# A change to a kernel

A Trainium2 kernel in raw Bass. Each change is traced through the code before it is run; then its result is given, and at the end why.

## The inputs

From the reference program:

~~~python
D_MODEL = 1024
BATCH = 1
SEQ = 256
DEPTH = 1
CONV_WIDTH = 512
CONV_KERNEL = 3
N_HEADS = 8
HEAD_DIM = 64
ATTN_WIDTH = N_HEADS * HEAD_DIM
MOBA_BLOCK = 256
MOBA_TOPK = 3
QUERY_CHUNK = 32
N_GROUPS = 4
EXPERTS_PER_GROUP = 8
N_EXPERTS = N_GROUPS * EXPERTS_PER_GROUP
EXPERT_TOPK = 2
D_EXPERT = 256
LN_EPS = 1e-5
IN_COLS = 3 * CONV_WIDTH + 3 * ATTN_WIDTH + 2 * D_MODEL
SPLITS = [CONV_WIDTH, 2 * CONV_WIDTH, 3 * CONV_WIDTH,
          3 * CONV_WIDTH + ATTN_WIDTH, 3 * CONV_WIDTH + 2 * ATTN_WIDTH,
          3 * CONV_WIDTH + 3 * ATTN_WIDTH, 3 * CONV_WIDTH + 3 * ATTN_WIDTH + D_MODEL]
kernel_name = 'hybrid_conv_moba_hmoe'
_drawn_inputs = setup_inputs
def setup_inputs(seed: int = 0) -> dict:
    key = jax.random.key(seed)
    ks = jax.random.split(key, 16)
    beta = (8.0 * DEPTH) ** -0.25
    nrm = lambda k, shape, sc: jax.random.normal(k, shape, jnp.float32) * sc
    ones = lambda n: jnp.ones((n,), jnp.float32)
    col_scale = jnp.concatenate([
        ones(CONV_WIDTH), ones(CONV_WIDTH), beta * ones(CONV_WIDTH),
        ones(ATTN_WIDTH), ones(ATTN_WIDTH), beta * ones(ATTN_WIDTH), ones(2 * D_MODEL)])
    return {
        'x': nrm(ks[0], (BATCH, SEQ, D_MODEL), 1.0),
        'w_in': nrm(ks[1], (DEPTH, D_MODEL, IN_COLS), D_MODEL ** -0.5) * col_scale,
        'conv_w': nrm(ks[2], (DEPTH, CONV_KERNEL, CONV_WIDTH), CONV_KERNEL ** -0.5),
        'w_out_conv': nrm(ks[3], (DEPTH, CONV_WIDTH, D_MODEL), beta * CONV_WIDTH ** -0.5),
        'w_out_attn': nrm(ks[4], (DEPTH, ATTN_WIDTH, D_MODEL), beta * ATTN_WIDTH ** -0.5),
        'w_o': nrm(ks[5], (DEPTH, D_MODEL, D_MODEL), beta * D_MODEL ** -0.5),
        'ln1_g': 1.0 + nrm(ks[6], (DEPTH, D_MODEL), 0.02),
        'ln1_b': nrm(ks[7], (DEPTH, D_MODEL), 0.02),
        'w_router_group': nrm(ks[8], (DEPTH, D_MODEL, N_GROUPS), D_MODEL ** -0.5),
        'w_router_expert': nrm(ks[9], (DEPTH, D_MODEL, N_EXPERTS), D_MODEL ** -0.5),
        'w_gate': nrm(ks[10], (DEPTH, N_EXPERTS, D_MODEL, D_EXPERT), beta * D_MODEL ** -0.5),
        'w_up': nrm(ks[11], (DEPTH, N_EXPERTS, D_MODEL, D_EXPERT), beta * D_MODEL ** -0.5),
        'w_down': nrm(ks[12], (DEPTH, N_EXPERTS, D_EXPERT, D_MODEL), beta * D_EXPERT ** -0.5),
        'ln2_g': 1.0 + nrm(ks[13], (DEPTH, D_MODEL), 0.02),
        'ln2_b': nrm(ks[14], (DEPTH, D_MODEL), 0.02),
    }
def setup_inputs(seed=0):
    import zlib
    import numpy as np
    out = dict(_drawn_inputs(seed))
    spreads = {}
    factors = {'ln1_b': 2.755, 'ln2_g': 7.51, 'ln2_b': 7.873, 'ln1_g': 2.675}
    for name, (base, spread) in spreads.items():
        noise = np.random.default_rng([zlib.crc32(name.encode()), seed]).standard_normal(out[name].shape)
        drawn = base * np.exp(spread * noise) if base else spread * noise
        out[name] = __import__('jax').numpy.asarray(drawn.astype(out[name].dtype))
    for name, factor in factors.items():
        out[name] = (out[name] * factor).astype(out[name].dtype)
    return out
~~~

## The kernel

This version passes the check below. Parts that the changes do not touch are left out, as marked.

~~~python
import numpy as np
import concourse.bass as bass
from concourse import mybir
from contextlib import ExitStack
F32 = mybir.dt.float32
F32R = mybir.dt.float32r
BF16 = mybir.dt.bfloat16
I32 = mybir.dt.int32
ALU = mybir.AluOpType
ACT = mybir.ActivationFunctionType
AX = mybir.AxisListType
P = 128
SEQ, DM = 256, 1024
TT = SEQ // P
KC = DM // P
CW, AW = 512, 512
CC = CW // P
NH, HD = 8, 64
NG, EPG, DE = 4, 8, 256
NE = NG * EPG
FC = DE // P
QE = 4
NQ = NE // QE
SLOTS = P // QE
NL = NG + NE
EPS = 1e-5
ALPHA = 2.0 ** 0.25
SCALE = HD ** -0.5
MASKED = -1e30
MAX_ROUNDS = NQ + TT * SEQ // SLOTS
N_CONSTS = 11
N_SMALL = 16 * 7
FAR = 1000000
COL_B, COL_C, COL_X, COL_Q, COL_K, COL_V = (CW * i for i in range(6))
COL_GA = 3 * CW + 3 * AW
COL_GB = COL_GA + DM
GRP = 2 * P
NRAW, NSPL = 2, 4
HALF = 512
X1_PARTS = TT
Y_PIECES = ((4, 0, HALF), (5, HALF, HALF + HALF // 2), (6, HALF + HALF // 2, DM))
NY = len(Y_PIECES)
WARM_X, WARM_UNIT, WARM_NORM = 4, 8, 4
WARM_ROUND = 4, 3
WARM_LAST = 2, 4, 6
WARM_ROUTE = 9
KHALF = KC // 2
KPARTS = ((0, 2), (2, KHALF), (KHALF, KC))
XG_BANK = 4, 7, 5
NK = len(KPARTS)
def hybrid_block(nc, x, w_in, conv_w, w_out_conv, w_out_attn, w_o, ln1_g, ln1_b,
# ... lines 52 to 56 left out
    wa_v = w_out_attn[0, :, :].rearrange("(j p) d -> p j d", p=P)
    wo_v = w_o[0, :, :].rearrange("(j p) d -> p j d", p=P)
    convw_v = conv_w[0, :, :].rearrange("i (j p) -> p j i", p=P)
    gcol_v = ln1_g[0, :].rearrange("(p k) -> p k", k=KC)
    bcol_v = ln1_b[0, :].rearrange("(p k) -> p k", k=KC)
    wrg_v = w_router_group[0, :, :].rearrange("(p k) g -> p k g", k=KC)
    wre_v = w_router_expert[0, :, :].rearrange("(p k) e -> p k e", k=KC)
    wg_v = w_gate[0, :, :, :].rearrange("e (p k) f -> p e k f", k=KC)
    wu_v = w_up[0, :, :, :].rearrange("e (p k) f -> p e k f", k=KC)
    wd_v = w_down[0, :, :, :].rearrange("e (p j) d -> p e j d", j=FC)
    ctx = ExitStack()
    with ctx:
        def sb(name, shape, dt=F32, where=ctx):
            return where.enter_context(nc.sbuf_tensor(name, shape, dt))
        def sem(name):
            return ctx.enter_context(nc.semaphore(name))
        x1_scope = ExitStack()
        x1 = sb("x1", [P, TT, DM], where=x1_scope)
        x1_scope.close()
        dn_x_scope = ExitStack()
        dn_x = sb("dn_x", [P, FC, DM], where=dn_x_scope)
        dn_x_scope.close()
        x1n = sb("x1n", [P, TT, DM])
        pick = sb("pick", [P, TT, QE, SLOTS])
        rank = sb("rank", [P, TT, NE])
        ident = sb("ident", [P, P])
        gcol = sb("gcol", [P, KC])
        bcol = sb("bcol", [P, KC])
        slot_id = sb("slot_id", [P, SLOTS])
        half_neg = sb("half_neg", [P, TT])
        stats = sb("stats", [P, TT, 2, 6])
        moments = sb("moments", [P, TT, 2])
        rstd = sb("rstd", [P, TT])
        rs = sb("rs", [P, 5, TT])
        bounds = sb("bounds", [P, 16], I32)
        quad_of = sb("quad_of", [P, MAX_ROUNDS + 1], I32)
        comb = sb("comb", [P, TT, NE])
        gu0 = sb("gu0", [P, QE, 2, KC, DE])
        dn_scope = ExitStack()
        qT = sb("qT", [P, CC, SEQ], where=dn_scope)
        kT = sb("kT", [P, CC, SEQ], where=dn_scope)
        vv = sb("vv", [P, TT, AW], where=dn_scope)
        dist = sb("dist", [P, 3, P], where=dn_scope)
        sc = sb("sc", [P, 2, 3, P], where=dn_scope)
        pT = sb("pT", [P, 2, 3, P], where=dn_scope)
        nmax = sb("nmax", [P, 2, 2], where=dn_scope)
        rsum = sb("rsum", [P, 2, 2], where=dn_scope)
        rinv = sb("rinv", [P, 2, 2], where=dn_scope)
        cc_t = sb("cc_t", [P, 2, SEQ], where=dn_scope)
        u_t = sb("u_t", [P, 2, 2 + SEQ], where=dn_scope)
        cv_t = sb("cv_t", [P, 2, SEQ], where=dn_scope)
        z_t = sb("z_t", [P, SEQ], where=dn_scope)
        dn_scope.close()
        dn = sb("dn", [P, QE, FC, DM])
        mix_scope = ExitStack()
        xh = sb("xh", [P, KC, SEQ], F32R, mix_scope)
        xl = sb("xl", [P, KC, SEQ], F32R, mix_scope)
        raw = sb("raw", [P, NRAW, KC * GRP], where=mix_scope)
        wh = sb("wh", [P, NSPL, KC * P], F32R, mix_scope)
        wl = sb("wl", [P, NSPL, KC * P], F32R, mix_scope)
        mix_scope.close()
# ... lines 118 to 122 left out
        dn_z_scope = ExitStack()
        dn_z = sb("dn_z", [P, FC, DM], where=dn_z_scope)
        dn_z_scope.close()
        lng = sb("lng", [P, DM])
        lnb = sb("lnb", [P, DM])
        o_scope = ExitStack()
        oh = sb("oh", [P, CC, SEQ], F32R, o_scope)
# ... lines 130 to 134 left out
        dn_o_scope = ExitStack()
        dn_o = sb("dn_o", [P, FC, DM], where=dn_o_scope)
        dn_o_scope.close()
        ln_row = sb("ln_row", [P, 2, DM])
        y_scope = ExitStack()
        yh = sb("yh", [P, 2, SEQ], F32R, y_scope)
# ... lines 141 to 191 left out
        before = sb("before", [P, P], BF16, route_scope)
# ... lines 193 to 204 left out
        bank = [ctx.enter_context(nc.psum_tensor(f"bank{i}", [P, HALF], F32)) for i in range(8)]
        gu = [gu0, gu1]
        dn_early = [dn_z, dn_o, dn_x, dn_r]
        NE_EARLY = len(dn_early)
        result = gu0[:, 0, 0, :, :].rearrange("p k c -> p (k c)").rearrange("p (t d) -> p t d", t=TT)
# ... lines 210 to 226 left out
        ln2_done = sem("ln2_done")
# ... lines 228 to 256 left out
        sums_zeroed = sem("sums_zeroed")
        seeded = sem("seeded")
        sig_done = sem("sig_done")
        y_done = sem("y_done")
        yh_done = sem("yh_done")
        yl_done = sem("yl_done")
        dve_link = sem("dve_link")
        nmax_done = sem("nmax_done")
        moment_done = sem("moment_done")
        rstd_done = sem("rstd_done")
        z_sb = [sem(f"z_sb{t}") for t in range(TT)]
        neg_mean_done = sem("neg_mean_done")
        x1p_done = sem("x1p_done")
        acc_done = sem("acc_done")
        wrb_done = sem("wrb_done")
        bias_ps = sem("bias_ps")
        bias_read = sem("bias_read")
        x1_done = sem("x1_done")
        x1T_ps = sem("x1T_ps")
        parts_ps = sem("parts_ps")
        lT_done = sem("lT_done")
        logit_ps = sem("logit_ps")
        gexp_in = sem("gexp_in")
        gexp_done = sem("gexp_done")
        routed = sem("routed")
        rank_ps = sem("rank_ps")
        rank_read = sem("rank_read")
        rounds_done = sem("rounds_done")
        y_link = sem("y_link")
        rstd2_done = sem("rstd2_done")
        scaled_done = sem("scaled_done")
        centred_done = sem("centred_done")
        diag_done = sem("diag_done")
        normed_ps = [sem(f"normed_ps{t}") for t in range(TT)]
        result_done = [[sem(f"result_done{t}{h}") for h in range(2)] for t in range(TT)]
        round_link = sem("round_link")
        bank_free = {b: sem(f"bank_free{b}") for b in (4, 5, 6, 7)}
        y_taken = [sem(f"y_taken{i}") for i in range(NY)]
        pick_done = sem("pick_done")
        xg_ps = sem("xg_ps")
        xg_a = sem("xg_a")
        xg_v = sem("xg_v")
        put_ps = sem("put_ps")
        put_done = sem("put_done")
        gate_ps = [sem(f"gate_ps{i}") for i in range(2)]
        gu_ps = sem("gu_ps")
        pickw_done = sem("pickw_done")
        sg_done = sem("sg_done")
        hT_ps = sem("hT_ps")
        hT_done = sem("hT_done")
        y_ps = sem("y_ps")
        added = sem("added")
        phase_a = ([("q", 0), ("q", 1), ("k", 0), ("k", 1), ("v", 0), ("v", 1)]
                   + [(n, c) for c in range(CC // 2) for n in ("cc", "cx", "cb")])
        lead = [("ga", 0), ("gb", 0), ("ca", 0)]
        NA = len(phase_a)
        PB = NA + len(lead)
        JP = KC // 2
        START = {"q": COL_Q, "k": COL_K, "v": COL_V, "cc": COL_C, "cx": COL_X, "cb": COL_B,
                 "ga": COL_GA, "gb": COL_GB}
        sequence = (phase_a + lead
                    + [x for j in range(JP - 1) for x in (("ga", j + 1), ("gb", j + 1), ("ca", j + 1), ("wo", j))]
                    + [("wo", JP - 1)])
        UNITS = 2 * len(sequence)
        U0 = 2 * PB
        UPJ = 8
        APART_AT = P // 2
        AHEAD = NSPL - 2
        UA = 12
        LAST_PROBS = UA + 3 * CC
        assert UPJ % NSPL == 0 and UNITS == U0 + UPJ * (JP - 1) + 2
        def unit(n):
            return sequence[n // 2][0], 2 * sequence[n // 2][1] + n % 2
        def evacuated(n):
            mine = ("q", "k", "v", "cc")
            on_act = unit(n)[0] in mine
            return on_act, sum((unit(m)[0] in mine) == on_act for m in range(n + 1))
        block = ctx.enter_context(nc.Block())
        @block.sync
        def _(sp):
            def load_pair(slot, kind, idx, first=False):
                s = raw_in[slot]
                dst = raw[:, slot, :].rearrange("p (k c) -> p k c", k=KC)
                if kind in START:
                    for i, k in enumerate((0, KC // 2)):
                        sp.dma_start(dst[:, k:k + KC // 2, :],
                                     win_v[:, k:k + KC // 2, bass.ds(idx * GRP + START[kind], GRP)]
                                     ).then_inc(first_in[i] if first else s, 16)
                elif kind == "ca":
                    sp.dma_start(dst[:, 0:CC, :], wc_v[:, :, bass.ds(idx * GRP, GRP)]).then_inc(s, 16)
# ... lines 347 to 352 left out
            def load_gu(h, q, experts=range(QE), parts=range(2)):
                for c in parts:
                    for e in experts:
                        sp.dma_start(gu[h][:, e, c, :, :],
                                     (wg_v, wu_v)[c][:, bass.ds(q * QE + e, 1), :, :]).then_inc(gu_in[h], 16)
            def load_dn_one(q, e):
                sp.dma_start(dn[:, bass.ds(e, 1), :, :],
                             wd_v[:, bass.ds(q * QE + e, 1), :, :]).then_inc(dn_in[q % 2], 16)
            def load_dn(q):
                for e in range(QE):
                    load_dn_one(q, e)
            def load_dn_cols(i, q):
                _, lo, hi = Y_PIECES[i]
                if i == 0:
                    for j in range(FC):
                        sp.dma_start(dn[:, :, j, lo:hi],
                                     wd_v[:, q * QE:(q + 1) * QE, j, lo:hi]).then_inc(dn_left_in[j], 16)
                    sp.dma_start(dn[:, :, 0, hi:DM],
                                 wd_v[:, q * QE:(q + 1) * QE, 0, hi:DM]).then_inc(dn_first_rows_in, 16)
                else:
                    sp.dma_start(dn[:, :, 1, lo:hi],
                                 wd_v[:, q * QE:(q + 1) * QE, 1, lo:hi]).then_inc(dn_cols_in[i], 16)
            def load_last_gu(c):
                for e in range(QE):
                    for i in range(2 if c and e == QE - 1 else 1):
                        ks = slice(i * KHALF, (i + 1) * KHALF) if c and e == QE - 1 else slice(0, KC)
                        sp.dma_start(gu[(NQ - 1) % 2][:, e, c, ks, :],
                                     (wg_v, wu_v)[c][:, (NQ - 1) * QE + e, ks, :]
                                     ).then_inc(last_up_end if i else last_gu_in[c][e], 16)
# ... lines 382 to 405 left out
            def load_dn_early(i, rows=slice(0, FC)):
                sp.dma_start(dn_early[i][:, rows, :], wd_v[:, QE + i, rows, :]).then_inc(dn_early_in, 16)
# ... lines 408 to 427 left out
            def through(q):
                return sp.value_load(bounds[0:1, bass.ds(q, 1)], min_val=1, max_val=MAX_ROUNDS)
# ... lines 430 to 436 left out
            load_gu(0, 2, parts=[1])
            sp.wait_ge(y_ps, NY * over)
            load_dn(2)
            sp.wait_ge(gu_ps, through(2))
            load_gu(1, 3, parts=[0])
            sp.wait_ge(y_ps, NY * through(2))
            for i, v in enumerate((ln1_g, ln1_b)):
                sp.dma_start(ln_row[0:1, i, :], v[0:1, :]).then_inc(ln_in, 16)
            load_gu(1, 3, parts=[1])
            sp.wait_ge(y_ps, NY * through(3))
            load_dn(3)
            for q in range(4, NQ - 1):
                sp.wait_ge(gu_ps, through(q - 1))
                load_gu(q % 2, q)
                sp.wait_ge(y_ps, NY * through(q))
                load_dn(q)
            sp.wait_ge(gu_ps, through(NQ - 2))
            for c in range(2):
                load_last_gu(c)
            sp.wait_ge(y_ps, NY * through(NQ - 1))
            for i in range(NY):
                load_dn_cols(i, NQ - 1)
            for t, h in ((0, 1), (0, 0), (1, 1)):
                cols = slice(h * HALF, (h + 1) * HALF)
                sp.wait_ge(result_done[t][h], 1)
                sp.dma_start(out_v[:, t, cols], result[:, t, cols]).then_inc(out_done, 16)
            sp.wait_ge(out_done, 16 * 2 * TT)
        @block.gpsimd
        def _(pool):
            linked = [0]
            def link(ins):
                linked[0] += 1
                ins.then_inc(pool_link, 1)
                pool.wait_ge(pool_link, linked[0])
            def const(ins):
                ins.then_inc(consts, 1)
            link(pool.memset(ident[:, :], 0.0))
            pool.affine_select(out=ident[:, :], in_=ident[:, :], compare_op=ALU.not_equal, fill=1.0,
# ... lines 475 to 493 left out
            const(pool.iota(round_id[:, :], pattern=[[1, MAX_ROUNDS + 1]], base=0, channel_multiplier=0,
                            allow_small_or_imprecise_dtypes=True))
            const(pool.memset(half_neg[:, :], -0.5))
            for dst, src in ((convw[:, :, 0], convw_v[:, :, 0]), (convw[:, :, 1], convw_v[:, :, 1]),
                             (convw[:, :, 2], convw_v[:, :, 2]), (gcol[:, :], gcol_v), (bcol[:, :], bcol_v),
                             (wrg[:, :, :], wrg_v), (wre[:, :, :], wre_v)):
                pool.dma_start(dst, src, allow_slow_non_contiguous=True).then_inc(small_in, 16)
            pool.wait_ge(consts, N_CONSTS)
            for t in range(TT):
                pool.wait_ge(moment_done, t + 1)
                pool.tensor_tensor(rstd[:, t:t + 1], moments[:, t, 1:2], half_neg[:, 0:1],
                                   ALU.pow).then_inc(rstd_done, 1)
            pool.wait_ge(ln_in, 32)
            link(pool.tensor_scalar(ln_row[0:1, :, :], ln_row[0:1, :, :], ALPHA, None, ALU.mult))
            pool.partition_broadcast(lng[:, :], ln_row[0:1, 0, :]).then_inc(ln_row_done, 1)
            pool.partition_broadcast(lnb[:, :], ln_row[0:1, 1, :]).then_inc(ln_row_done, 1)
            pool.wait_ge(ln_row_done, 2)
            by_chunk = [v[:, :].rearrange("q (p k) -> q k p", k=KC) for v in (lng, lnb)]
            pool.wait_ge(rounds_done, 1)
            pool.wait_ge(y_ps, 2 * pool.value_load(bounds[0:1, 4:5], min_val=1, max_val=MAX_ROUNDS))
            for t in range(TT):
                into = x1n[:, t, :].rearrange("q (p k) -> q k p", k=KC)
                link(pool.tensor_tensor(into, x1p[:, t, :, :], by_chunk[0], ALU.mult))
                pool.tensor_tensor(into, into, by_chunk[1], ALU.add).then_inc(x1_done, 1)
            pool.wait_ge(x1_done, X1_PARTS)
            for i, v in enumerate((ln2_g, ln2_b)):
                pool.dma_start(ln_row[0:1, i, :], v[0:1, :]).then_inc(ln2_in, 16)
            pool.wait_ge(ln2_in, 32)
            for i, v in enumerate((lng, lnb)):
                pool.partition_broadcast(v[:, :], ln_row[0:1, i, :]).then_inc(ln2_done, 1)
            for t in range(TT):
                pool.wait_ge(moment_done, TT + t + 1)
                pool.tensor_tensor(rstd[:, t:t + 1], moments[:, t, 1:2], half_neg[:, 0:1],
                                   ALU.pow).then_inc(rstd2_done, 1)
        @block.scalar
        def _(act):
            def high(n, j=None):
                pair, s, more = n // 2, n % NSPL, 0 if j is None else j
                if n % 2 == 0:
                    act.wait_ge(raw_in[pair % NRAW], more * 16 * UPJ // NRAW
                                + 32 * (pair // NRAW + (pair % NRAW > 0)))
                if n >= NSPL:
                    by_pair = n % 2 == 0 and unit(n - NSPL)[0] == "v"
                    act.wait_ge(unit_done, more * UPJ + n - NSPL + 1 + by_pair)
                act.activation(wh[:, s, :].rearrange("p (k c) -> p k c", k=KC),
                               raw[:, pair % NRAW, :].rearrange("p (k c) -> p k c", k=KC)
                               [:, :, n % 2 * P:(n % 2 + 1) * P], ACT.Copy).then_inc(hi_done, 1)
            def attention(i):
                c = i // 3
                if i % 3 == 0 and 1 <= c <= CC:
                    for j in range(2):
                        act.wait_ge(pT_ps, 2 * (c - 1) + j + 1)
                        if c >= 2:
                            act.wait_ge(pv_ps, c - 1)
                        act.activation(pT[:, j, :, :],
                                       bank[2 + j][:, 0:3 * P].rearrange("p (b q) -> p b q", b=3),
                                       ACT.Copy).then_inc(pT_done, 1)
                if i % 3 == 0 and c < CC:
                    for j in range(2):
                        act.wait_ge(nmax_done, 2 * c + j + 1)
                        act.activation(sc[:, j, 0, :], sc[:, j, 0, :], ACT.Exp, bias=nmax[:, j, 0:1],
                                       accum_out=rsum[:, j, 0:1])
                        act.activation(sc[:, j, 1:3, :], sc[:, j, 1:3, :], ACT.Exp,
                                       bias=nmax[:, j, 1:2], accum_out=rsum[:, j, 1:2]
                                       ).then_inc(exp_done, 1)
# ... lines 559 to 562 left out
            def x_high(b):
                act.wait_ge(xT_ps, b + 1)
                act.activation(xh[:, 2 * b:2 * b + 2, :],
                               bank[b][:, :].rearrange("p (k s) -> p k s", k=2),
                               ACT.Copy).then_inc(xh_done, 1)
            def gates(done, halves=range(2)):
                for m in halves:
                    act.wait_ge(unit_done, done + m + 1)
                    act.activation(sig[:, m, :], bank[4 + m][:, :], ACT.Sigmoid).then_inc(sig_done, 1)
            for n in range(2):
                for h in range(2):
# ... lines 574 to 577 left out
                    ks = slice(h * KC // 2, (h + 1) * KC // 2)
                    ins = act.activation(wh[:, n, :].rearrange("p (k c) -> p k c", k=KC)[:, ks, :],
                                         raw[:, 0, :].rearrange("p (k c) -> p k c", k=KC)
                                         [:, ks, n * P:(n + 1) * P], ACT.Copy)
                    ins.then_inc(hi_done if h else first_hi, 1)
            for n in range(2, NSPL):
                high(n)
# ... lines 585 to 613 left out
            def y_high(j, m):
                act.wait_ge(y_done, 2 * j + m + 1)
                act.wait_ge(unit_done, UPJ * j + U0 + m - 1)
                act.activation(yh[:, m, :], yt[:, m, :], ACT.Copy).then_inc(yh_done, 1)
# ... lines 618 to 643 left out
            for t in range(TT):
                act.wait_ge(z_sb[t], 2)
                act.activation(x1p[:, t, :, :], x1[:, t, :].rearrange("q (p k) -> q k p", k=KC), ACT.Identity,
                               scale=rstd[:, t:t + 1], bias=neg_mean[:, t:t + 1]).then_inc(x1p_done, 1)
            def take_gathered(n):
                for i in range(NK - 1):
                    act.wait_ge(xg_ps, NK * n - (NK - 1) + i)
                    lo = KPARTS[i][0]
                    for k in range(*KPARTS[i]):
                        act.activation(xg[:, k, :], bank[XG_BANK[i]][:, (k - lo) * P:(k - lo + 1) * P], ACT.Identity,
                                       scale=gcol[:, k:k + 1], bias=bcol[:, k:k + 1]).then_inc(xg_a, 1)
            def compute(n):
# ... lines 656 to 663 left out
                for i in (0, 2):
                    b, lo, hi = Y_PIECES[i]
                    act.wait_ge(y_ps, NY * n - (NY - 1) + i)
                    act.activation(ys[:, lo:hi], bank[b][:, 0:hi - lo], ACT.Copy).then_inc(y_taken[i], 1)
            act.wait_ge(gexp_in, 1)
            act.activation(e_out, e_in, ACT.Exp).then_inc(gexp_done, 1)
# ... lines 670 to 677 left out
            for t in range(TT):
                act.wait_ge(rstd2_done, t + 1)
                act.activation(by_rstd[:, t, :], ident[:, :], ACT.Copy, scale=rstd[:, t:t + 1]).then_inc(diag_done, 1)
                if t == 0:
                    act.wait_ge(diag_done, 1)
                    act.activation(by_mean[:, 0, :], by_rstd[:, 0, :], ACT.Copy,
                                   scale=moments[:, 0, 0:1]).then_inc(diag_done, 1)
            for t, b in enumerate((4, 7)):
                act.wait_ge(normed_ps[t], 1)
                act.activation(result[:, t, 0:HALF], bank[b][:, :], ACT.Copy).then_inc(result_done[t][0], 1)
            act.wait_ge(result_done[1][0], 1)
            act.dma_start(out_v[:, 1, 0:HALF], result[:, 1, 0:HALF]).then_inc(out_done, 16)
        @block.vector
        def _(dve):
            linked = [0]
            def link(ins):
                linked[0] += 1
                ins.then_inc(dve_link, 1)
                dve.wait_ge(dve_link, linked[0])
            def low(n, j=None):
                pair, s, more = n // 2, n % NSPL, 0 if j is None else j
                dve.wait_ge(hi_done, more * UPJ + n + 1)
                dve.tensor_tensor(wl[:, s, :].rearrange("p (k c) -> p k c", k=KC),
                                  raw[:, pair % NRAW, :].rearrange("p (k c) -> p k c", k=KC)
                                  [:, :, n % 2 * P:(n % 2 + 1) * P],
                                  wh[:, s, :].bitcast(F32).rearrange("p (k c) -> p k c", k=KC),
                                  ALU.subtract).then_inc(lo_done, 1)
            def attention(i):
                c = i // 3
                if i % 3 == 0 and c < CC:
                    for j in range(2):
# ... lines 709 to 711 left out
                        dve.scalar_tensor_tensor(
                            sc[:, j, :, :], dist[:, :, :], float(2.0 ** (-8.0 * (2 * c + j + 1) / NH)),
                            bank[j][:, 0:3 * P].rearrange("p (b k) -> p b k", b=3),
                            ALU.mult, ALU.add).then_inc(score_sb, 1)
                    for j in range(2):
                        dve.wait_ge(score_sb, 2 * c + j + 1)
# ... lines 718 to 720 left out
                if i % 3 == 1 and c < CC:
                    dve.wait_ge(exp_done, 2 * c + 2)
                    link(dve.reciprocal(rinv[:, :, :], rsum[:, :, :]))
                    for j in range(2):
                        dve.tensor_scalar(sc[:, j, 0, :], sc[:, j, 0, :], rinv[:, j, 0:1], None, ALU.mult)
                        dve.tensor_scalar(sc[:, j, 1:3, :], sc[:, j, 1:3, :], rinv[:, j, 1:2], None,
                                          ALU.mult).then_inc(prob_done, 1)
                if i % 3 == 2 and 1 <= c <= CC:
                    dve.wait_ge(oh_done, c)
# ... lines 730 to 733 left out
            def x_low(b):
                dve.wait_ge(xh_done, b + 1)
                dve.tensor_tensor(xl[:, 2 * b:2 * b + 2, :],
                                  bank[b][:, :].rearrange("p (k s) -> p k s", k=2),
                                  xh[:, 2 * b:2 * b + 2, :].bitcast(F32),
                                  ALU.subtract).then_inc(xl_done, 1)
            for n in range(2):
                for h in range(2):
# ... lines 742 to 746 left out
                    ins = dve.tensor_tensor(wl[:, n, :].rearrange("p (k c) -> p k c", k=KC)[:, ks, :],
# ... lines 748 to 750 left out
                                            ALU.subtract)
                    ins.then_inc(lo_done if h else first_lo, 1)
            for n in range(2, NSPL):
                low(n)
            def scale_router():
                dve.wait_ge(consts, N_CONSTS)
                dve.wait_ge(small_in, N_SMALL)
                dve.tensor_tensor(both[:, :], ident[:, 0:NL], ident[:, APART_AT:APART_AT + NL], ALU.add)
                for v, cols in ((wrg, slice(0, NG)), (wre, slice(NG, NL))):
                    for w, o in ((gcol, 0), (bcol, NL)):
                        ins = dve.tensor_tensor(wr[:, :, o + cols.start:o + cols.stop], v[:, :, :],
                                                w[:, :].unsqueeze(2).to_broadcast([P, KC, cols.stop - cols.start]),
                                                ALU.mult)
                link(ins)
                dve.tensor_reduce(rsum_b[:, :], wr[:, :, :].rearrange("p k c -> p c k"), AX.X,
                                  ALU.add).then_inc(wrb_done, 1)
            for n in range(U0):
                kind, c = unit(n)
# ... lines 769 to 774 left out
                if kind == "cx":
                    dve.wait_ge(unit_done, n + 1)
                    dve.wait_ge(evac_a, evacuated(n - 2)[1])
                    dve.tensor_tensor(u[:, 2:], src, cc_t[:, c % 2, :], ALU.mult).then_inc(evac_v, 1)
                if kind == "cb":
                    dve.wait_ge(unit_done, n + 1)
                    dve.tensor_tensor(z_t[:, :], src, cv, ALU.mult).then_inc(evac_v, 1)
                    dve.wait_ge(evac_v, evacuated(n)[1])
                    dve.engine_nop().then_inc(z_done, 1)
                    if UA <= n < U0 - 2:
                        attention(n - UA)
                if kind == "cx":
                    dve.wait_ge(evac_v, evacuated(n)[1])
                    link(dve.tensor_scalar(cv, u[:, 2:], convw[:, c, 2:3], None, ALU.mult))
                    link(dve.scalar_tensor_tensor(cv, u[:, 1:1 + SEQ], convw[:, c, 1:2], cv,
                                                  ALU.mult, ALU.add))
                    link(dve.scalar_tensor_tensor(cv, u[:, 0:SEQ], convw[:, c, 0:1], cv,
                                                  ALU.mult, ALU.add))
                if n + NSPL < U0 + AHEAD:
                    low(n + NSPL)
                if kind == "cb":
                    dve.wait_ge(zh_done, c + 1)
                    dve.tensor_tensor(zl[:, c, :], z_t[:, :], zh[:, c, :].bitcast(F32),
                                      ALU.subtract).then_inc(zl_done, 1)
                    dve.wait_ge(zl_done, c + 1)
            def y_chunk(j, m, done):
                dve.wait_ge(unit_done, done + m + 1)
                dve.wait_ge(sig_done, 2 * j + m + 1)
                dve.tensor_tensor(sig[:, m, :], sig[:, m, :], bank[6 + m][:, :],
                                  ALU.mult).then_inc(y_link, 1)
                dve.wait_ge(y_link, 2 * j + m + 1)
                dve.tensor_tensor(yt[:, m, :], sig[:, m, 0:SEQ], sig[:, m, SEQ:2 * SEQ],
                                  ALU.add).then_inc(y_done, 1)
            def y_low(j, m):
                dve.wait_ge(yh_done, 2 * j + m + 1)
                dve.tensor_tensor(yl[:, m, :], yt[:, m, :], yh[:, m, :].bitcast(F32),
                                  ALU.subtract).then_inc(yl_done, 1)
            for m in range(2):
                y_chunk(0, m, U0 - 2)
            with dve.Fori(0, JP - 1) as j:
                for i in range(UPJ):
                    low(U0 + i + AHEAD, j)
                    if i < 2:
                        y_low(j, i)
                    if i >= 6:
                        y_chunk(j + 1, i - 6, UPJ * j + U0 + 4)
            for m in range(2):
                y_low(JP - 1, m)
            def variance(t):
                link(dve.bn_aggr(moments[:, t, :], stats[:, t, :, :]))
                dve.tensor_scalar(moments[:, t, 1:2], moments[:, t, 1:2], EPS, None,
                                  ALU.add).then_inc(moment_done, 1)
            dve.wait_ge(bias_ps, 1)
            dve.tensor_copy(rsum_b[:, :], bank[4][:, 0:2 * NL]).then_inc(bias_read, 1)
            for t in range(TT):
                dve.wait_ge(z_sb[t], 1)
                dve.bn_stats(stats[:, t, 0, :], x1[:, t, 0:HALF])
                dve.wait_ge(z_sb[t], 2)
                link(dve.bn_stats(stats[:, t, 1, :], x1[:, t, HALF:DM]))
                variance(t)
            dve.wait_ge(x1T_ps, 4)
            dve.tensor_copy(x1T[:, KC // 2:KC, P:2 * P],
                            bank[7][:, :].rearrange("p (k s) -> p k s", s=P)).then_inc(bank_free[7], 1)
            dve.wait_ge(rstd_done, 2)
            dve.scalar_tensor_tensor(neg_mean[:, :], moments[:, :, 0], -1.0, rstd[:, :],
                                     ALU.mult, ALU.mult).then_inc(neg_mean_done, 1)
            def take_parts(t):
                dve.wait_ge(parts_ps, t + 1)
                dve.tensor_copy(lT[:, t, :], bank[4 + t][:, 0:P]).then_inc(lT_done, 1)
            take_parts(0)
            dve.wait_ge(neg_mean_done, 1)
            dve.wait_ge(bias_read, 1)
            for t in range(TT):
                ins = dve.scalar_tensor_tensor(offs[:, t, :], rsum_b[:, 0:NL], neg_mean[:, t:t + 1],
                                               rsum_b[:, NL:2 * NL], ALU.mult, ALU.add)
            take_parts(1)
            link(ins)
            def over(v, n):
                return v.unsqueeze(2).to_broadcast([P, TT, n])
            def first_max(v, key, n, top, eq, hot, scratch, op=ALU.is_equal):
                link(dve.tensor_reduce(top, v, AX.X, ALU.max))
                for t in range(TT):
                    ins = dve.scalar_tensor_tensor(eq[:, t, :], v[:, t, :], top[:, t:t + 1], key,
                                                   ALU.is_ge, ALU.mult)
                link(ins)
                link(dve.tensor_reduce(scratch, eq, AX.X, ALU.max))
                link(dve.tensor_tensor(hot, eq, over(scratch, n), op))
# ... lines 862 to 868 left out
            for t in range(TT):
                ins = dve.scalar_tensor_tensor(logit[:, t, :], bank[4][:, t * NL:(t + 1) * NL],
                                               rstd[:, t:t + 1], offs[:, t, :], ALU.mult, ALU.add)
            link(ins)
            first_max(gl, group_key[:, :], NG, gtop, geq, gother, tmp, ALU.not_equal)
            for t in range(TT):
                ins = dve.scalar_tensor_tensor(masked[:, t, :].rearrange("p (g e) -> p g e", g=NG),
                                               gother[:, t, :].unsqueeze(2).to_broadcast([P, NG, EPG]), MASKED,
                                               el[:, t, :].rearrange("p (g e) -> p g e", g=NG),
                                               ALU.mult, ALU.add)
            link(ins)
            for t in range(TT):
                ins = dve.max(top[:, t, :], masked[:, t, :])
# ... lines 882 to 885 left out
            link(dve.tensor_tensor(hot[:, :, :, :], expert_id[:, :].unsqueeze(1).unsqueeze(1).to_broadcast(
                [P, TT, 2, NE]), top_id[:, :, 0:2].unsqueeze(3).to_broadcast([P, TT, 2, NE]), ALU.is_equal))
            dve.tensor_tensor(chosen[:, :, :], hot1, hot2, ALU.add).then_inc(routed, 1)
            dve.tensor_tensor(e_in[:, :, 0:NG], gl, over(gtop, NG), ALU.subtract)
            dve.tensor_tensor(e_in[:, :, NG], top2, top1, ALU.subtract).then_inc(gexp_in, 1)
# ... lines 891 to 895 left out
            def pick_slots(quad):
                for t in range(TT):
                    dve.tensor_tensor(pick[:, t, :, :],
                                      slot_id[:, :].unsqueeze(1).to_broadcast([P, QE, SLOTS]),
                                      rank[:, t, bass.ds(quad * QE, QE)].unsqueeze(2).to_broadcast(
                                          [P, QE, SLOTS]), ALU.is_equal).then_inc(pick_done, 1)
# ... lines 902 to 912 left out
            link(dve.tensor_tensor(passed[0:1, :, :], round_id[0:1, :].unsqueeze(2).to_broadcast([1, n_c, NQ]),
                                   rf[:, 3, NQ:2 * NQ].unsqueeze(1).to_broadcast([1, n_c, NQ]), ALU.is_ge))
            link(dve.tensor_reduce(quad_f[0:1, :], passed[0:1, :, :], AX.X, ALU.add))
            dve.tensor_scalar(quad_of[0:1, :], quad_f[0:1, :], float(NQ - 1), None, ALU.min)
            dve.tensor_scalar(bounds[0:1, NQ + 1:NQ + 2], rf[:, 3, 2 * NQ - 1:2 * NQ], -1.0, None, ALU.add)
            dve.tensor_copy(bounds[0:1, 0:NQ + 1], rf[:, 3, NQ - 1:2 * NQ]).then_inc(rounds_done, 1)
            def take_gathered(n):
                dve.wait_ge(xg_ps, NK * n)
                for k in range(KC // 2, KC):
                    dve.tensor_scalar(xg[:, k, :], bank[5][:, k % 4 * P:(k % 4 + 1) * P],
                                      gcol[:, k:k + 1], bcol[:, k:k + 1], ALU.mult, ALU.add).then_inc(xg_v, 1)
            dve.wait_ge(gexp_done, 1)
            link(dve.tensor_reduce(gsum, e_out[:, :, 0:NG], AX.X, ALU.add))
            link(dve.scalar_tensor_tensor(w1, e_out[:, :, NG], 1.0, gsum, ALU.add, ALU.mult))
            link(dve.reciprocal(w1, w1))
            link(dve.tensor_tensor(w2, w1, e_out[:, :, NG], ALU.mult))
            dve.tensor_tensor(comb[:, :, :], hot1, over(w1, NE), ALU.mult)
            link(dve.tensor_tensor(part[:, :, :], hot2, over(w2, NE), ALU.mult))
            link(dve.tensor_tensor(comb[:, :, :], comb[:, :, :], part[:, :, :], ALU.add))
            def weigh_slots(n, quad):
                dve.wait_ge(pick_done, 2 * n)
                for t in range(TT):
                    dve.tensor_tensor(pick[:, t, :, :], pick[:, t, :, :],
                                      comb[:, t, bass.ds(quad * QE, QE)].unsqueeze(2).to_broadcast(
                                          [P, QE, SLOTS]), ALU.mult).then_inc(pickw_done, 1)
                dve.tensor_scalar(rank[:, :, bass.ds(quad * QE, QE)], rank[:, :, bass.ds(quad * QE, QE)],
                                  float(-SLOTS), None, ALU.add).then_inc(round_link, 1)
            def compute(c, coming):
                dve.wait_ge(sg_done, c + 1)
                dve.tensor_tensor(sg[:, :], sg[:, :], bank[6][:, 0:DE],
                                  ALU.mult).then_inc(round_link, 1)
                dve.wait_ge(round_link, 2 * c + 2)
                dve.wait_ge(gu_ps, c + 1)
                dve.tensor_tensor(hs[:, :], sg[:, :], bank[5][:, 0:DE],
                                  ALU.mult).then_inc(bank_free[6], 1)
                dve.wait_ge(put_ps, c + 1)
                pick_slots(coming)
            def take_y(c):
                b, lo, hi = Y_PIECES[1]
                dve.wait_ge(y_ps, NY * c + 2)
                dve.tensor_copy(ys[:, lo:hi], bank[b][:, 0:hi - lo]).then_inc(y_taken[1], 1)
            take_gathered(1)
            weigh_slots(1, 0)
            dve.wait_ge(rounds_done, 1)
            last = dve.value_load(bounds[0:1, NQ + 1:NQ + 2], min_val=NQ - 1, max_val=MAX_ROUNDS)
            with dve.Fori(0, last) as c:
                coming = dve.value_load(quad_of[0:1, bass.ds(c + 1, 1)], min_val=0, max_val=NQ - 1)
                compute(c, coming)
                take_y(c)
                take_gathered(c + 2)
                weigh_slots(c + 2, coming)
            compute(last, NQ - 1)
            first = 2 * TT + TT * NY * last
            dve.wait_ge(ln2_done, 2)
            dve.tensor_scalar(less_scaled, lng[:, 0:HALF], -1.0, None, ALU.mult)
            dve.wait_ge(added, first + 1)
            dve.bn_stats(stats[:, 0, 0, :], bank[0][:, :])
            take_y(last)
            dve.wait_ge(added, first + TT)
            dve.bn_stats(stats[:, 1, 0, :], bank[2][:, :])
            dve.tensor_tensor(scaled, bank[0][:, :], lng[:, 0:HALF], ALU.mult).then_inc(scaled_done, 1)
            for t in range(TT):
                dve.wait_ge(added, first + TT + (NY - 1) * (t + 1))
                link(dve.bn_stats(stats[:, t, 1, :], bank[2 * t + 1][:, :]))
                variance(t)
            def centre(dst, t, h):
                cols = slice(h * HALF, (h + 1) * HALF)
                return dve.scalar_tensor_tensor(dst, bank[2 * t + h][:, :], moments[:, t, 0:1], lng[:, cols],
                                                ALU.subtract, ALU.mult)
            def finish(t, h):
                cols = slice(h * HALF, (h + 1) * HALF)
                dve.scalar_tensor_tensor(result[:, t, cols], result[:, t, cols], rstd[:, t:t + 1], lnb[:, cols],
                                         ALU.mult, ALU.add).then_inc(result_done[t][h], 1)
            dve.wait_ge(moment_done, 2 * TT)
            link(centre(result[:, 0, HALF:DM], 0, 1))
            centre(centred, 1, 0).then_inc(centred_done, 1)
            dve.wait_ge(rstd2_done, TT)
            finish(0, 1)
            link(centre(result[:, 1, HALF:DM], 1, 1))
            finish(1, 1)
        @block.tensor
        def _(pe):
            def low_words(n):
                s = n % NSPL
                return (wh[:, s, :].rearrange("p (k c) -> p k c", k=KC),
                        wl[:, s, :].rearrange("p (k c) -> p k c", k=KC))
            def product(dst, n, ks, high_in, low_in):
                h, l = low_words(n)
                for i, k in enumerate(ks):
                    if n == 0 and k % 2 == 0:
                        pe.wait_ge(xl_done, k // 2 + 1)
                    if n < 2 and k % (KC // 2) == 0:
                        pe.wait_ge(lo_done if k else first_lo, n + 1)
                    for w, v in ((h, high_in), (h, low_in), (l, high_in)):
                        mm = pe.matmul(dst, w[:, k, :], v[:, i, :], start=(i == 0 and w is h and v is high_in),
                                       stop=(i == len(ks) - 1 and w is l))
                return mm
            def zero_sums():
                for b in range(2 * TT):
                    mm = pe.matmul(bank[b][:, :], zeros_b[:, :],
                                   zeros_b[:, :].unsqueeze(1).to_broadcast([P, HALF // P, P]),
                                   start=True, stop=True, skip_group_check=True)
                return mm
            def add_residual():
                for t in range(TT):
                    for h in range(2):
                        pe.matmul(bank[2 * t + h][:, :], ident[:, :], x1n[:, t, h * HALF:(h + 1) * HALF],
                                  start=False, stop=True, skip_group_check=True).then_inc(added, 1)
            def branches(n, j, m):
                pe.wait_ge(lo_done, UPJ * j + n + 1)
                if m == 0:
                    pe.wait_ge(ol_done, CC)
                    pe.wait_ge(zl_done, CC)
                product(bank[6 + m][:, 0:SEQ], n, range(CC), zh, zl)
                product(bank[6 + m][:, SEQ:2 * SEQ], n, range(CC, KC), oh, ol).then_inc(unit_done, 1)
# ... lines 1028 to 1063 left out
            def stay_warm(n, b=7):
                for _ in range(n):
                    pe.matmul(bank[b][:, 0:P], ident[:, :], ident[:, :], start=True, stop=True)
# ... lines 1067 to 1152 left out
            def transpose_tile(t):
                pe.wait_ge(z_sb[t], 2)
                for k in range(KC):
                    mm = pe.transpose(bank[4 + 2 * t + k // 4][:, (k % 4) * P:(k % 4 + 1) * P],
                                      x1[:, t, k::KC], ident[:, :])
                    if k % 4 == 3:
                        mm.then_inc(x1T_ps, 1)
            def logit_parts(t):
                for k in range(KC):
                    if t and k % KHALF == 0:
                        pe.wait_ge(bank_free[6 + k // KHALF], 1)
                    at = APART_AT * (k % 2)
                    mm = pe.matmul(bank[4 + t][at:at + NL, 0:P], wr[:, k, 0:NL], x1T[:, k, t * P:(t + 1) * P],
                                   start=False, stop=True, skip_group_check=True)
                mm.then_inc(parts_ps, 1)
            def logits(t):
                pe.wait_ge(lT_done, t + 1)
                return pe.matmul(bank[4][:, t * NL:(t + 1) * NL], lT[:, t, :], both[:, :],
                                 start=True, stop=True, skip_group_check=True)
# ... lines 1172 to 1180 left out
            logits(1).then_inc(logit_ps, 1)
            pe.wait_ge(moment_done, TT)
            zero_sums()
            stay_warm(WARM_ROUTE)
# ... lines 1185 to 1192 left out
            def gather(c, parts):
                for i in parts:
                    lo, hi = KPARTS[i]
                    for k in range(lo, hi):
                        for t in range(TT):
                            if k == 0:
                                pe.wait_ge(pick_done, 2 * c + t + 1)
                            mm = pe.matmul(bank[XG_BANK[i]][:, (k - lo) * P:(k - lo + 1) * P], x1p[:, t, k, :],
                                           pick[:, t, :, :].rearrange("p e s -> p (e s)"),
                                           start=(t == 0), stop=(t == TT - 1))
                    mm.then_inc(xg_ps, 1)
            pe.wait_ge(x1p_done, TT)
            def dn_loaded(q):
                if q == 1:
                    pe.wait_ge(dn_early_in, 16 * (NE_EARLY + 1))
                else:
                    pe.wait_ge(dn_in[q % 2], 16 * QE * ((q - q % 2) // 2 + 1 - q % 2))
            def dn_of(q, e):
                return dn_early[e] if q == 1 else dn[:, e, :, :]
            def quad(q, first, half, loads, last_quad):
                    w = gu[half]
                    end = pe.alloc_register(f"end{q}")
                    with pe.Fori(first, end) as c:
# ... lines 1216 to 1277 left out
                        def scatter(i, tiles=range(TT)):
                            _, lo, hi = Y_PIECES[i]
                            pe.wait_ge(y_taken[i], c + 1)
                            if i == 0:
                                pe.wait_ge(put_done, c + 1)
                            for t in tiles:
                                pe.matmul(bank[2 * t + lo // HALF][:, lo % HALF:lo % HALF + hi - lo],
                                          put[:, t * P:(t + 1) * P], ys[:, lo:hi], start=False, stop=True,
                                          skip_group_check=True).then_inc(added, 1)
                        if last_quad:
                            down(0, [0])
# ... lines 1289 to 1304 left out
            for q in range(NQ):
                begin = quad(q, begin, q % 2, q // 2 + 1, q == NQ - 1)
                if q == 4:
                    pe.wait_ge(x1_done, X1_PARTS)
                    add_residual()
            pe.wait_ge(ln2_done, 2)
            pe.matmul(bank[4][:, :], ident[:, :], lnb[:, 0:HALF], start=True, stop=False, skip_group_check=True)
            pe.matmul(bank[7][:, :], ident[:, :], lnb[:, 0:HALF], start=True, stop=False, skip_group_check=True)
# ... lines 1313 to 1322 left out
_INS = ['x', 'w_in', 'conv_w', 'w_out_conv', 'w_out_attn', 'w_o', 'ln1_g', 'ln1_b',
        'w_router_group', 'w_router_expert', 'w_gate', 'w_up', 'w_down', 'ln2_g', 'ln2_b']
def kernel(**inputs):
# ... lines 1326 to 1331 left out
    for name in _INS:
        a = _np.ascontiguousarray(inputs[name])
        arrays[f"in_{name}"] = a
        args.append(nc.dram_tensor(f"in_{name}", a.shape, _mybir.dt.from_np(a.dtype),
                                   kind="ExternalInput").ap())
    args.append(nc.dram_tensor("out_0", (1, SEQ, DM), _mybir.dt.float32, kind="ExternalOutput").ap())
# ... lines 1338 to 1341 left out
~~~

## The check

Each version is built for the chip and then run in the instruction-level simulator with its race detector on. The run must end, and the outputs must be finite and agree with the reference within bounds. A version can fail by a data race, a semaphore race, a deadlock, NaN or inf, wrong values, a read of memory that it has not written, or a refusal by the build. The simulator fills memory that was never written with NaN and refuses most reads of bytes that still belong to an earlier tile.

## Change 1, to the kernel above

~~~diff
--- before.py
+++ after.py
@@ -84,7 +84,7 @@
         bcol = sb("bcol", [P, KC])
         slot_id = sb("slot_id", [P, SLOTS])
         half_neg = sb("half_neg", [P, TT])
-        stats = sb("stats", [P, TT, 2, 6])
+        stats = sb("stats", [P, TT, NY, 6])
         moments = sb("moments", [P, TT, 2])
         rstd = sb("rstd", [P, TT])
         rs = sb("rs", [P, 5, TT])
@@ -284,6 +284,7 @@
         rounds_done = sem("rounds_done")
         y_link = sem("y_link")
         rstd2_done = sem("rstd2_done")
+        centre_done = sem("centre_done")
         scaled_done = sem("scaled_done")
         centred_done = sem("centred_done")
         diag_done = sem("diag_done")
@@ -521,10 +522,11 @@
             pool.wait_ge(ln2_in, 32)
             for i, v in enumerate((lng, lnb)):
                 pool.partition_broadcast(v[:, :], ln_row[0:1, i, :]).then_inc(ln2_done, 1)
-            for t in range(TT):
-                pool.wait_ge(moment_done, TT + t + 1)
-                pool.tensor_tensor(rstd[:, t:t + 1], moments[:, t, 1:2], half_neg[:, 0:1],
-                                   ALU.pow).then_inc(rstd2_done, 1)
+            pool.wait_ge(ln2_done, 2)
+            pool.wait_ge(rstd2_done, 1)
+            pool.wait_ge(centre_done, 1)
+            pool.scalar_tensor_tensor(result[:, 0, HALF:DM], result[:, 0, HALF:DM], rstd[:, 0:1], lnb[:, HALF:DM],
+                                      ALU.mult, ALU.add).then_inc(result_done[0][1], 1)
         @block.scalar
         def _(act):
             def high(n, j=None):
@@ -821,7 +823,7 @@
             for m in range(2):
                 y_low(JP - 1, m)
             def variance(t):
-                link(dve.bn_aggr(moments[:, t, :], stats[:, t, :, :]))
+                link(dve.bn_aggr(moments[:, t, :], stats[:, t, 0:2, :]))
                 dve.tensor_scalar(moments[:, t, 1:2], moments[:, t, 1:2], EPS, None,
                                   ALU.add).then_inc(moment_done, 1)
             dve.wait_ge(bias_ps, 1)
@@ -967,14 +969,19 @@
             dve.tensor_scalar(less_scaled, lng[:, 0:HALF], -1.0, None, ALU.mult)
             dve.wait_ge(added, first + 1)
             dve.bn_stats(stats[:, 0, 0, :], bank[0][:, :])
-            take_y(last)
             dve.wait_ge(added, first + TT)
             dve.bn_stats(stats[:, 1, 0, :], bank[2][:, :])
             dve.tensor_tensor(scaled, bank[0][:, :], lng[:, 0:HALF], ALU.mult).then_inc(scaled_done, 1)
-            for t in range(TT):
-                dve.wait_ge(added, first + TT + (NY - 1) * (t + 1))
-                link(dve.bn_stats(stats[:, t, 1, :], bank[2 * t + 1][:, :]))
-                variance(t)
+            take_y(last)
+            def last_sums(t):
+                for i in range(1, NY):
+                    _, lo, hi = Y_PIECES[i]
+                    dve.wait_ge(added, first + TT + (NY - 1) * t + i)
+                    ins = dve.bn_stats(stats[:, t, i, :], bank[2 * t + 1][:, lo - HALF:hi - HALF])
+                link(ins)
+                link(dve.bn_aggr(moments[:, t, :], stats[:, t, :, :]))
+                dve.tensor_scalar(rstd[:, t:t + 1], moments[:, t, 1:2], EPS, -0.5,
+                                  ALU.add, ALU.pow).then_inc(rstd2_done, 1)
             def centre(dst, t, h):
                 cols = slice(h * HALF, (h + 1) * HALF)
                 return dve.scalar_tensor_tensor(dst, bank[2 * t + h][:, :], moments[:, t, 0:1], lng[:, cols],
@@ -983,12 +990,12 @@
                 cols = slice(h * HALF, (h + 1) * HALF)
                 dve.scalar_tensor_tensor(result[:, t, cols], result[:, t, cols], rstd[:, t:t + 1], lnb[:, cols],
                                          ALU.mult, ALU.add).then_inc(result_done[t][h], 1)
-            dve.wait_ge(moment_done, 2 * TT)
-            link(centre(result[:, 0, HALF:DM], 0, 1))
+            last_sums(0)
+            centre(result[:, 0, HALF:DM], 0, 1).then_inc(centre_done, 1)
+            last_sums(1)
             centre(centred, 1, 0).then_inc(centred_done, 1)
+            link(centre(result[:, 1, HALF:DM], 1, 1))
             dve.wait_ge(rstd2_done, TT)
-            finish(0, 1)
-            link(centre(result[:, 1, HALF:DM], 1, 1))
             finish(1, 1)
         @block.tensor
         def _(pe):
~~~

### Trace

**Step 1. The hunks.**
- H1: `stats` grows from `[P, TT, 2, 6]` to `[P, TT, NY, 6]`, with NY = 3.
- H2: new semaphore `centre_done`.
- H3, Pool: the `moment_done` waits and the `ALU.pow` into `rstd` go. Waits on `ln2_done`, `rstd2_done`, `centre_done` come in, then a `scalar_tensor_tensor` on `result[:, 0, HALF:DM]` that increments `result_done[0][1]`.
- H4: `variance` aggregates `stats[:, t, 0:2, :]`.
- H5, Vector: `take_y(last)` moves below the `scaled` write. `last_sums` takes statistics of banks 1 and 3 piece by piece and writes `rstd`, incrementing `rstd2_done`.
- H6, Vector: `centre` and `finish` are reordered; `finish(0, 1)` goes.

**Step 2. Space and first-phase statistics.** `stats` goes from 2·2·6·4 = 96 bytes to 2·3·6·4 = 144 bytes per partition, which is small growth. The first phase writes indices 0 and 1 only, and `variance` now reads only 0:2, so no unwritten group is read. In the second phase, groups 0, 1, 2 of each tile are written: 0 by the two early `bn_stats`, 1 and 2 by `last_sums`. The counts are 512, 256, 256, covering all 1024 columns. Each `bn_stats` takes at most 512 elements. No missing writer.

**Step 3. Semaphore totals.** `moment_done` ends at TT = 2 instead of 4. The remaining printed waiters are Pool's first loop (1, 2) and the PE's `pe.wait_ge(moment_done, TT)`; both are met. `rstd2_done` gets 1 and 2, both from Vector in order. ACT waits for t + 1, Pool for 1, Vector for 2. `centre_done` gets one increment and has one waiter. `result_done[0][1]` had its increment in `finish(0, 1)` and now has it on Pool, once; SP waits for 1. `centred_done` still gets 1. All waits can be met.

**Step 4. Does moving `take_y(last)` deadlock?** `first` = 2·TT + TT·NY·last = 4 + 6·last. Vector waits for first + 1, then first + 2, before `y_taken[1]` is raised for the last round. PE's `scatter(i)` waits only for its own `y_taken[i]`, plus `put_done` for i = 0. The first two increments are piece 0 on tiles 0 and 1, since the old code read `bank[0]` at first + 1 and `bank[2]` at first + 2. Piece 0 is copied by ACT: `for i in (0, 2)` ends in `y_taken[i]`. No printed wait puts piece 1's copy ahead of piece 0's scatter. The exact last-quad order and `down` are partly left out. On the printed lines there is no cycle.

**Step 5. Does the earlier `scaled` write harm `ys`?** The declaration of `scaled` is left out. Before the change `scaled` could be written after `ys[:, 512:768]` was filled and before its scatter finished, so a shared address would already have been a hazard. The reversed order adds only `take_y` writing those columns afterwards. That closes against the former overlap.

**Step 6. New `rstd` writer.** `tensor_scalar(rstd[:, t:t + 1], moments[:, t, 1:2], EPS, -0.5, ALU.add, ALU.pow)` computes (var + eps)^-0.5, the same quantity as before. `moments` comes from a linked `bn_aggr`. ACT's old reads of `rstd` for `x1p` precede `x1p_done`, which PE awaits before the gathers whose `xg_ps` Vector has awaited. `finish(1, 1)` reads `rstd` behind `dve.wait_ge(rstd2_done, TT)`. The Trainium skill does not list `pow` for Vector or refuse it; nothing printed forbids it.

**Step 7. The Pool instruction.** Operands are `result`, `rstd`, `lnb`, all SBUF, so the no-PSUM rule for GpSimd is kept. `result` is ordered by `centre_done`, `rstd` by `rstd2_done`, and `lnb`, written by Pool's own broadcast, by `pool.wait_ge(ln2_done, 2)`. `result` lies in `gu0`; the last quad is 7 and uses `gu[1]`, so those bytes are idle. SP's store waits for `result_done[0][1]`. Closed.

**Step 8. Accumulated banks, trip by trip.** The old waits were first + 4 before `bank[1]` and first + 6 before `bank[3]`. Each bank 2t + 1 receives piece 1 (columns 0:256) and piece 2 (columns 256:512), so those counts require tile-major increments: +3 and +4 are tile 0's two pieces, +5 and +6 tile 1's.

The new waits are `first + TT + (NY - 1) * t + i`:
- t = 0, i = 1: +3, reads `bank[1][:, 0:256]`.
- t = 0, i = 2: +4, reads `bank[1][:, 256:512]`.
- t = 1, i = 1: +5, reads `bank[3][:, 0:256]`.
- t = 1, i = 2: +6, reads `bank[3][:, 256:512]`.

Question: at +3, can PE be writing `bank[1]`? The fourth increment belongs to the other piece of tile 0, whose matmul writes `bank[2 * t + lo // HALF]` = `bank[1]` too, on all 128 partitions. Its wait is `y_taken[2]` (or `y_taken[1]`, should the two be swapped), raised by ACT or by the earlier `take_y`, neither of which waits for the read. No semaphore from `bn_stats` goes to PE between these scatters; the next is `rstd2_done`, after both reads. So the `bn_stats` at +3 and the next scatter are unordered, in the same bank and same quadrants. The columns are disjoint if piece 1 comes first; if piece 2 comes first the bytes overlap as well.

**Step 9. Do disjoint columns excuse it?** The Trainium skill's page "PSUM — Partial Sum Buffer" says a TensorE write and a VectorE read on one bank and 32-partition quadrant at once raise a collision error even at disjoint columns, and that guards must go by bank and quadrant, not address. The same happens at +5: `bank[3][:, 0:256]` is read while the sixth scatter writes `bank[3]`. The late `take_y(last)` makes overlap likelier, since ACT can have raised `y_taken[2]` by then and PE runs both scatters back to back.

**Step 10. Other bank reads.** `centre(…, 0, 1)` reads `bank[1]` after +4 while PE writes `bank[3]`, no longer `bank[1]`. `centre(centred, 1, 0)` reads `bank[2]` after +6. `bn_stats` on `bank[0]` at +1 coincides with piece 0's write to `bank[2]`. `scaled` reads `bank[0]` when all its writes are done. These are in separate banks.

**Step 11. Weighing.** Counts, buffers and arithmetic close. The one fault is the half-bank statistics read with no order against PE's next write to that bank, first at added = first + 3 on `bank[1]`, then on `bank[3]`. The residual doubt is whether the detector judges PSUM by bank or by address, and the left-out scatter order. The forecast is a data race in the form of a PSUM bank conflict.

Verdict before the run: it fails with a data race (chance of passing: 27 in 100).

### Result

The version was refused by the build.

~~~text
ValueError: I-473: Engine Pool is invalid for TensorScalarPtr instruction. Must be DVE. A scalar_tensor_tensor runs only on the Vector engine (DVE), and the compiler refuses the program. Use nc.vector.scalar_tensor_tensor
  line 1345, in kernel: hybrid_block(nc, *args)
  line 465, in hybrid_block: @block.gpsimd
  line 528, in _: pool.scalar_tensor_tensor(result[:, 0, HALF:DM], result[:, 0, HALF:DM], rstd[:, 0:1], lnb[:, HALF:DM],
~~~

## Trying a fix

The build refuses `pool.scalar_tensor_tensor` at line 528 with I-473: as the message puts it, a scalar_tensor_tensor runs only on the Vector engine (DVE). Change 1 moved `finish(0, 1)` to Pool and kept that operation; step 7 weighed only its memory and order. A repair can keep the work on Pool in operations that Pool accepts. Two `tensor_tensor` calls do this: multiply by `rstd[:, 0:1]` broadcast over 512 columns, then add `lnb`. The product is linked, so the add cannot read it early. No other printed `pool` line has this operation. The refusal leaves step 8 untested: by the Trainium skill's PSUM page, a Vector read at first + 3 may collide with the next scatter into `bank[1]`. Both pieces of a tile are therefore awaited, at counts first + 4 and first + 6.

~~~diff
--- before.py
+++ after.py
@@ -526,6 +526,8 @@
             pool.wait_ge(rstd2_done, 1)
             pool.wait_ge(centre_done, 1)
-            pool.scalar_tensor_tensor(result[:, 0, HALF:DM], result[:, 0, HALF:DM], rstd[:, 0:1], lnb[:, HALF:DM],
-                                      ALU.mult, ALU.add).then_inc(result_done[0][1], 1)
+            link(pool.tensor_tensor(result[:, 0, HALF:DM], result[:, 0, HALF:DM],
+                                    rstd[:, 0:1].to_broadcast([P, HALF]), ALU.mult))
+            pool.tensor_tensor(result[:, 0, HALF:DM], result[:, 0, HALF:DM], lnb[:, HALF:DM],
+                               ALU.add).then_inc(result_done[0][1], 1)
         @block.scalar
         def _(act):
@@ -977,5 +979,5 @@
                 for i in range(1, NY):
                     _, lo, hi = Y_PIECES[i]
-                    dve.wait_ge(added, first + TT + (NY - 1) * t + i)
+                    dve.wait_ge(added, first + TT + (NY - 1) * (t + 1))
                     ins = dve.bn_stats(stats[:, t, i, :], bank[2 * t + 1][:, lo - HALF:hi - HALF])
                 link(ins)
~~~

Pool now uses only `tensor_tensor`, which the passing kernel already runs there, and `link` orders the product before the sum. `result_done[0][1]` still rises once. The statistics keep their pieces, but each bank is read only after both of its scatters, at the counts the passing kernel used. What remains uncertain is the two-dimensional broadcast of `rstd`, `ALU.pow` on Vector, `bn_aggr` over groups of unequal count, and the left-out place of `scaled` now that `take_y(last)` runs after it. A pass is likely. Chance of passing: 76 in 100.

The patched version was refused by the build.

~~~text
DOES NOT COMPILE: (TensorScalarPtr: I-1412)Source Kernel "kernel:"File "kernel.py",line 985 [INTERNAL_ERROR] [NCC_IXCG864] ISA check failed
 6# 0x00005561109A659B in bin/walrus_driver
[cut]
~~~

### A second try, on top of the first

I-473 is gone, so its cause was right; that refusal hid a second one. Codegen now refuses I-1412, a TensorScalarPtr at line 985, with NCC_IXCG864, an ISA check; the output is cut and names no field. The diff puts the `rstd` write at line 983, and the first patch's two added lines move it to 985: `dve.tensor_scalar(..., EPS, -0.5, ALU.add, ALU.pow)`. Step 6 let it pass. The passing kernel runs `ALU.add` with EPS in this form on Vector, and its only printed `ALU.pow` is a Pool `tensor_tensor`, so `ALU.pow` is the likely offender. The repair must get the power from an accepted instruction: Vector adds EPS and raises `moment_done`, and Pool raises to -0.5 before its finish. The piecewise statistics and Pool's finish stay.

~~~diff
--- before.py
+++ after.py
@@ -524,5 +524,9 @@
                 pool.partition_broadcast(v[:, :], ln_row[0:1, i, :]).then_inc(ln2_done, 1)
             pool.wait_ge(ln2_done, 2)
-            pool.wait_ge(rstd2_done, 1)
+            for t in range(TT):
+                pool.wait_ge(moment_done, TT + t + 1)
+                pool.tensor_tensor(rstd[:, t:t + 1], moments[:, t, 1:2], half_neg[:, 0:1],
+                                   ALU.pow).then_inc(rstd2_done, 1)
+            pool.wait_ge(rstd2_done, TT)
             pool.wait_ge(centre_done, 1)
             link(pool.tensor_tensor(result[:, 0, HALF:DM], result[:, 0, HALF:DM],
@@ -983,6 +987,6 @@
                 link(ins)
                 link(dve.bn_aggr(moments[:, t, :], stats[:, t, :, :]))
-                dve.tensor_scalar(rstd[:, t:t + 1], moments[:, t, 1:2], EPS, -0.5,
-                                  ALU.add, ALU.pow).then_inc(rstd2_done, 1)
+                dve.tensor_scalar(moments[:, t, 1:2], moments[:, t, 1:2], EPS, None,
+                                  ALU.add).then_inc(moment_done, 1)
             def centre(dst, t, h):
                 cols = slice(h * HALF, (h + 1) * HALF)
~~~

Both instructions now have the form of the passing kernel. `moment_done` again reaches 4 and `rstd2_done` 2. Vector raises both late `moment_done` counts before it waits for `rstd2_done`, so the exchange has no cycle, and Pool waits for both powers before it reads `rstd`. Codegen may have stopped before it judged Pool's broadcast multiply. The unequal groups in `bn_aggr` and the moved `take_y(last)` are still untested, but a pass is likely. Chance of passing: 80 in 100.

The patched version passed the check.

The pass confirms both edited instruction forms and the wait counts. The first try's edit to the `added` wait was proven by no run of its own; the patched version was not run on a chip. The patch cures both refusals but adds order: tile 0's finish on Pool waits for `rstd2_done` at TT. Tile 1's power could follow that finish. It gives up Vector's `rstd` write and the early half-bank read. "Its only printed `ALU.pow`" is false: two Pool loops have one.

## Why change 1 failed

The rule for Pool comes from the first message: a fused scalar-and-two-tensor operation is accepted on Vector only, whatever its memories and waits. No semaphore value or address plays a part. Before the change this arithmetic stood in `finish(0, 1)` on the Vector engine, where the form is legal.

The first refusal hid a second one, at Vector's fused EPS-and-power `tensor_scalar`. If the power is the offender, the rule there is that each operation inside an instruction must be one that its engine's instruction check takes. A `tensor_scalar` with two operations is not itself the trouble: `take_gathered` runs one with `ALU.mult, ALU.add` on Vector in the passing kernel. Its scalars are per-partition columns, so two immediates in one instruction are not ruled out. The power is the likely offender, but the message names no field and the repair replaced the whole instruction. Before the change the power was taken on Pool by a `tensor_tensor` with `half_neg`, a form that the build accepts, and Vector only added EPS.

On a chip. The build refuses this version, so no program exists and nothing reaches a chip.

The trace in hindsight. Step 7 went wrong. It examined "`result`, `rstd`, `lnb`, all SBUF, so the no-PSUM rule for GpSimd is kept" and wrote "Closed", having tested memories and order but never whether Pool accepts the instruction. The starting kernel offered a hint, though no proof: every printed `scalar_tensor_tensor` is a `dve` call, while printed Pool arithmetic is `tensor_tensor` and `tensor_scalar`.

Step 6 also went wrong. It checked the formula and the order and took "nothing printed forbids it" as leave to run the power on Vector; the second refusal shows that this instruction does not build. Every power printed in the starting kernel is taken on Pool.

Step 8's arithmetic holds: +3 to +6 with half-bank reads of `bank[1]` and `bank[3]`. Its conflict was never run: the build stopped twice, and the patched version waits for both pieces of a tile. Step 8 also implies that `rstd2_done` goes to PE, but its printed waiters are on ACT, Pool and Vector. Step 11 called the race "the one fault", which is false: two refused instructions stood before any simulated access. The verdict's data race is wrong for the same reason: the version never reached the simulator.

To carry over. When a change moves an operation to another engine, check first that the engine accepts that instruction form and each operation in it, apart from operand memories and waits; a fused `scalar_tensor_tensor` is accepted on Vector only, and a form that the passing kernel already runs on that engine is the safer choice.
